# A change to a kernel

A Trainium2 kernel in raw Bass. Each change is traced through the code before it is run; then its result is given, and at the end why.

## The inputs

From the reference program:

~~~python
D_MODEL = 1024
BATCH = 1
SEQ = 256
DEPTH = 1
N_META = 16
HEAD_DIM = 64
SWA_Q_HEADS = D_MODEL // (2 * HEAD_DIM)
SWA_KV_HEADS = max(SWA_Q_HEADS // 4, 1)
SWA_GROUP = SWA_Q_HEADS // SWA_KV_HEADS
FOX_HEADS = D_MODEL // (2 * HEAD_DIM)
SWA_Q_W = SWA_Q_HEADS * HEAD_DIM
SWA_KV_W = SWA_KV_HEADS * HEAD_DIM
FOX_W = FOX_HEADS * HEAD_DIM
D_MIX = SWA_Q_W + FOX_W
OFF_QA = SWA_Q_W
OFF_KA = OFF_QA + SWA_KV_W
OFF_VA = OFF_KA + SWA_KV_W
OFF_QB = OFF_VA + FOX_W
OFF_KB = OFF_QB + FOX_W
OFF_VB = OFF_KB + FOX_W
D_PROJ = OFF_VB + FOX_HEADS
WINDOW = 128
BLOCK = 128
N_BUCKETS = 32
MAX_DISTANCE = 128
D_FF = -(-8 * D_MODEL // (3 * 256)) * 256
EPS = 1e-6
NEG_INF = -1e30
ROPE_THETA = 10000.0
NEG_INF_2 = -1e30
SWA_HEADS = 8
SWA_KV_HEADS_2 = 2
SWA_GROUP_2 = SWA_HEADS // SWA_KV_HEADS_2
SWA_HEAD_DIM = 64
SWA_WINDOW = 128
SWA_BLOCK = 128
MLA_HEADS = 8
MLA_Q_RANK = 256
MLA_KV_RANK = 128
MLA_NOPE_DIM = 64
MLA_ROPE_DIM = 32
MLA_V_DIM = 64
MLA_Q_BLOCK = 128
N_MOD = 6
def setup_inputs(seed=0):
    out = dict(first_inputs(seed))
    for name, value in second_inputs(seed + 1).items():
        if name != "x":
            out[name + "_2"] = value
    return out
def setup_inputs(seed=0):
    import zlib
    import numpy as np
    out = dict(_drawn_inputs(seed))
    spreads = {}
    factors = {'sinks': 8.0,
     'b_ada_2': 4.651,
     'swa_sink_2': 8.0,
     'mla_q_norm_2': 8.0,
     'mla_kv_norm_2': 8.0,
     'out_norm_swa_2': 102.644,
     'out_norm_mla_2': 106.204,
     'final_norm_2': 20.724,
     'w_peer_query_2': 5.998,
     'peer_sub_keys_2': 6.145,
     'peer_expert_u_2': 6.957,
     'peer_expert_v_2': 6.133}
    for name, (base, spread) in spreads.items():
        noise = np.random.default_rng([zlib.crc32(name.encode()), seed]).standard_normal(out[name].shape)
        drawn = base * np.exp(spread * noise) if base else spread * noise
        out[name] = __import__('jax').numpy.asarray(drawn.astype(out[name].dtype))
    for name, factor in factors.items():
        out[name] = (out[name] * factor).astype(out[name].dtype)
    return out
~~~

## The kernel

This version passes the check below. Parts that the changes do not touch are left out, as marked.

~~~python
from contextlib import ExitStack
import numpy as np
import concourse.bass as bass
from concourse import mybir
F32 = mybir.dt.float32
F32R = mybir.dt.float32r
U32 = mybir.dt.uint32
ALU = mybir.AluOpType
ACT = mybir.ActivationFunctionType
AX_X = mybir.AxisListType.X
P = 128
D = 1024
DC = D // P
SEQ = 256
META = 16
N1 = SEQ + META
N2 = SEQ
HEADS = 8
DH = 64
FF = 2816
FC = FF // P
EPS = 1e-6
NEG = -1e30
LOWEST = -3.0e38
WINDOW = 128
BUCKETS = 32
MAX_DISTANCE = 128
NOPE = 64
ROPE = 32
QK = NOPE + ROPE
QR_C = 2
KEYS = 128
TOPK = 16
PAIRS = HEADS * TOPK
TILE_COLS = [(0, P), (P, P), (2 * P, META)]
RING = 8
HIGHS = 4
LEAD = 3
N_QK1, N_V1, N_OUT, N_QK2, N_V2, N_QUERY, N_SUB = 13, 5, DC, 9, 1, 16, 2
N_FFN, N_DOWN, N_ADA = 2 * FC, FC, 6 * DC
# ... lines 41 to 43 left out
T_FFN = T_OUT1 + N_OUT
T_DOWN = T_FFN + N_FFN
# ... lines 46 to 48 left out
T_QUERY = T_OUT2 + N_OUT
T_SUB = T_QUERY + N_QUERY
T_UP = T_SUB + N_SUB
T_DOWN_E = T_UP + KEYS
T_END = T_DOWN_E + KEYS
assert T_UP % RING == 0
def split_of(t):
    assert not T_SUB <= t < T_UP
    return t if t < T_SUB else t - N_SUB
def tile_of(n):
    return n if n < T_SUB else n + N_SUB
VEC = {}
# ... lines 61 to 66 left out
N_VEC = _at
SLOT_HEAD = [c + 4 * half for c in range(4) for half in range(2)]
BIAS_OWN = (0, 255, 0, -127)
BIAS_PREV = (255, 255, P, -127)
BIAS_META1 = (510, 143, META + P, -127)
BIAS_META0 = (653, 143, META, -127)
BIAS_MM = (796, 31, 0, -15)
N_BIAS = 827
CONST = {}
# ... lines 76 to 81 left out
N_CONST = _at
def bucket_of(d):
    n = np.maximum(d, 0)
    exact = BUCKETS // 2
    nf = np.maximum(n, 1).astype(np.float32)
    large = exact + (np.log(nf / np.float32(exact)) / np.float32(np.log(MAX_DISTANCE / exact))
                     * np.float32(BUCKETS - exact)).astype(np.int32)
    return np.where(n < exact, n, np.minimum(large, BUCKETS - 1))
def shape_constants():
    out = np.zeros((P, N_CONST), np.float32)
    def put(name, a):
        at, n = CONST[name]
        assert a.shape[1] == n
        out[:a.shape[0], at:at + n] = a
    row = np.arange(P)
# ... lines 97 to 127 left out
    mask = np.zeros((HEADS, N_BIAS), np.float32)
    for at, n, d0, u0 in (BIAS_OWN, BIAS_PREV, BIAS_META1, BIAS_META0, BIAS_MM):
        d = d0 - (np.arange(n) + u0)
        hot[bucket_of(d), at + np.arange(n)] = 1.0
        dead = d < 0
        if (at, n, d0, u0) in (BIAS_OWN, BIAS_PREV):
            dead |= d >= WINDOW
        hot[:, at:at + n][:, dead] = 0.0
# ... lines 136 to 139 left out
def build(nc, x_t, weights, w_ada, cond_row, up_experts, down_experts, small, vectors, w_f, b_f, rel, const, scratch, out):
    ctx = ExitStack()
    with ctx:
        base = -(-nc.sbuf_base // 32) * 32
        top = [0]
        def put(name, shape, at=None, dt=F32):
            cols = int(np.prod(shape[1:]))
            if at is None:
                at = top[0]
                top[0] += cols
            return nc.alloc_sbuf_tensor_at(name, shape, dt, offset=base + 4 * at, align_bytes=4).ap()
        ring = put("ring", [P, RING, D])
        ring_low = put("ring_low", [P, RING, D], 0, F32R)
        w_high = put("w_high", [P, HIGHS, D], dt=F32R)
        x_at = top[0]
        x_both = put("x_both", [P, 2 * DC * N1 + P - META], dt=F32R)
        x_high = x_both[:, 0:DC * N1].rearrange("p (c n) -> p c n", n=N1)
# ... lines 157 to 160 left out
        eps = put("eps", [P, 1])
        ident = put("ident", [P, P])
        iota = put("iota", [P, P])
        ones = put("ones", [P, P])
        choice = put("choice", [P, 3, 2, PAIRS])
        gate_sum = put("gate_sum", [P, 2 * HEADS])
        choice_t = choice[:, :, :, :].rearrange("p k a n -> p k (a n)")
        arena = top[0]
        acts = put("acts", [P, KEYS, N2])
        assert base + 4 * top[0] <= nc.sbuf_usable_end
        end = top[0]
        top[0] = arena
        consts = put("consts", [P, N_CONST])
        def cst(name, rows=P):
            at, n = CONST[name]
            return consts[0:rows, at:at + n]
        squares = put("squares", [P, DC, N1])
        cond = put("cond", [P, D], top[0] - DC * N1)
        rstd = put("rstd", [P, N1])
        small_sb = put("small_sb", [P, QR_C * HEADS * QK + HEADS * (NOPE + DH)])
        w_f_sb = put("w_f_sb", [P, DC, HEADS])
        bf_sb = put("bf_sb", [P, 1])
        rel_sb = put("rel_sb", [P, HEADS])
        cum_q = put("cum_q", [P, 3, HEADS])
        stats = [put(f"stats{i}", [P, 16]) for i in range(2)]
        lin_at = top[0]
        lin_out = put("lin_out", [P, DC, N1])
        ada_slots = put("ada_slots", [P, 2, D], lin_at)
        ffn_at = top[0]
        qk = put("qk", [P, N_QK1, N1])
        k_mla = qk[:, 0:HEADS, 0:N2]
        v_nat = put("v_nat", [P, 3, N_V1 * P])
        score_at = top[0]
        probs_t = [put(f"probs_t{i}", [P, 3, 4 * P]) for i in range(2)]
        score = [put(f"score{i}", [P, 4, N1 + 2]) for i in range(2)]
        rope_tmp2 = put("rope_tmp2", [P, DC, N2], score_at)
        mixed_at = top[0]
        mixed = put("mixed", [P, DC, N1])
        f_work = put("f_work", [P, 6, N1], mixed_at)
        bias_at = top[0]
        bias1 = put("bias1", [P, HEADS, N1])
        bias_vec = put("bias_vec", [P, N_BIAS], top[0])
        bias0, biasm = put("bias0", [P, HEADS, N1 - P]), put("biasm", [P, HEADS, META])
        fox1, fox0, foxm = put("fox1", [P, HEADS, N1]), put("fox0", [P, HEADS, N1 - P]), put("foxm", [P, HEADS, META])
        assert top[0] <= end
        normed = put("normed", [P, DC, N1], bias_at)
        rope_q = put("rope_q", [P, 5, N2], bias_at + DC * N1)
        q_mla = put("q_mla", [P, HEADS, N2], bias_at + DC * N1 + 5 * N2)
        ffn_high = put("ffn_high", [P, FC, N1], ffn_at, F32R)
        ffn_low = put("ffn_low", [P, FC, N1], ffn_at + FC * N1, F32R)
        silu_sb = put("silu_sb", [P, 4, N1], ffn_at + 2 * FC * N1)
        assert ffn_at + 2 * FC * N1 + 4 * N1 <= bias_at + DC * N1 + 5 * N2 + DC * N2 and 2 * FC * N1 <= bias_at - ffn_at
        top[0] = arena + KEYS * N2 // 2
        keys_s = put("keys_s", [P, 2, 16, P])
        query_at = top[0]
        query = put("query", [P, 16, N2])
        spare = put("spare", [P, 16, P], query_at)
        cand = put("cand", [P, HEADS, TOPK * TOPK], query_at + 16 * P)
        cand2 = put("cand2", [P, HEADS, TOPK * TOPK], query_at)
        top_v, top_i, top_if = (put(n, [P, 16, TOPK]) for n in ("top_v", "top_i", "top_if"))
        best_v, best_i, best_a, best_f = (put(n, [P, HEADS, TOPK]) for n in ("best_v", "best_i", "best_a", "best_f"))
        assert top[0] <= end
        hot1 = put("hot1", [P, 2, 8, P], x_at)
        hot2 = put("hot2", [P, 2, 8, P], x_at + 16 * P)
        zeros = put("zeros", [P, 512], x_at + 4 * N1)
        psum = ctx.enter_context(nc.psum_tensor("psum", [P, 8, 512], F32))
        bank = [psum[:, b, :] for b in range(8)]
        flat = psum[:, :, :].rearrange("p b n -> p (b n)")
        names = """
# ... lines 230 to 233 left out
            cond_set ada_used mod_set
            scores_done scores_read max_set exp_done probs_set probs_turned probs_t_set
            attended mixed_set modulated resid_set silu_set ffn_act_set ffn_high_set ffn_low_set
            rot_done rope_set k_rope_set mla_up_done mla_up_set
# ... lines 238 to 241 left out
        s = {n: ctx.enter_context(nc.semaphore(n)) for n in names}
        landed = [ctx.enter_context(nc.semaphore(f"landed{i}")) for i in range(RING)]
        ada_landed = [ctx.enter_context(nc.semaphore(f"ada_landed{i}")) for i in range(2)]
        cond_landed = ctx.enter_context(nc.semaphore("cond_landed"))
        def vcol(name, j=0):
            at, n = VEC[name]
            assert j < n
            return vec[:, at + j:at + j + 1]
        R_F, R_QK1, R_V1 = 0, 1, 1 + N_QK1
        R_OUT1 = R_V1 + N_V1
        R_DOWN = R_OUT1 + DC
# ... lines 253 to 255 left out
        R_QUERY = R_OUT2 + DC
        units1 = [(kind, g, qt) for kind in (0, 1) for g in (0, 1) for qt in (0, 1, 2)]
        units2 = [(kind, g, qt) for kind in (2, 3) for g in (0, 1) for qt in (0, 1)]
        units = units1 + units2
        def shape_of(u):
            kind, _, qt = units[u]
            q0, nq = TILE_COLS[qt]
            if kind >= 2:
                return 0, N2, q0, nq
            return q0, N1 - q0, q0, nq
        def key_blocks(u):
            kind, _, qt = units[u]
            k0 = shape_of(u)[0]
            last = 3 if kind < 2 else 2
            first = qt if kind < 2 else 0
            return [(t, TILE_COLS[t][0] - k0, TILE_COLS[t][1]) for t in range(first, last)]
        flips = []
        for src, dst, rows in ((fox1, bias1, P), (fox0, bias0, P), (foxm, biasm, META)):
# ... lines 274 to 277 left out
        def has_sink(u):
            return units[u][0] in (0, 2)
# ... lines 280 to 295 left out
        def _(pool):
# ... lines 297 to 299 left out
            pool.wait_ge(s["norm_summed"], 1)
            pool.dma_start(cond[:, :], cond_row.partition_broadcast(P)).then_inc(cond_landed, 16)
            for j in range(2):
                pool.dma_start(ada_slots[:, j, :], w_ada[j]).then_inc(ada_landed[j], 16)
            pool.wait_ge(s["bias_vec_set"], 2)
            pool.dma_start(scratch, bias_vec[0:HEADS, :]).then_inc(s["bias_vec_stored"], 16)
            pool.wait_ge(s["bias_vec_stored"], 16)
            def rows(section, nq, nk):
                at, _, _, u0 = section
                return bass.AP(scratch.tensor, scratch.offset + at - u0 - (nq - 1), [[1, nq], [N_BIAS, HEADS], [1, nk]])
# ... lines 310 to 321 left out
            def second_distance(i, b):
                cols = choice_t[:, 1, bass.ds((i * 2 + b) * 8, 8)].unsqueeze(2).broadcast_to([P, 8, P])
                nc.gpsimd.tensor_tensor(hot2[:, b], iota[:, :].unsqueeze(1).broadcast_to([P, 8, P]), cols, ALU.subtract).then_inc(s["second_apart"], 1)
# ... lines 325 to 333 left out
        def _(act):
            steps = [0]
            def step(ins):
                steps[0] += 1
                ins.then_inc(s["scalar_step"], 1)
            def settle():
                act.wait_ge(s["scalar_step"], steps[0])
            act.dma_start(resid[:, :, :], x_t).then_inc(s["inputs_landed"], 16)
            act.dma_start(consts, const).then_inc(s["consts_landed"], 16)
            act.dma_start(vec[:, :], vectors).then_inc(s["consts_landed"], 16)
            act.dma_start(ident[:, :], const[:, 0:P]).then_inc(s["consts_landed"], 16)
            act.dma_start(iota[:, :], const[:, P:2 * P]).then_inc(s["consts_landed"], 16)
            act.dma_start(w_f_sb, w_f).then_inc(s["consts_landed"], 16)
# ... lines 347 to 349 left out
            def norm(k, src, chunks, n):
                nc.scalar.activation(squares[:, 0:chunks, 0:n], src, ACT.Square).then_inc(s["squared"], 1)
                act.wait_ge(s["norm_summed"], k)
                step(nc.scalar.activation(rstd[:, 0:n], bank[7][:, 0:n], ACT.Ln, bias=eps[:, 0:1], scale=1.0 / (chunks * P)))
                settle()
                nc.scalar.activation(rstd[:, 0:n], rstd[:, 0:n], ACT.Exp, scale=-0.5).then_inc(s["rstd_set"], 1)
            def high(t):
                n = split_of(t)
                act.wait_ge(landed[t % RING], 16 * (t // RING + 1))
                if n >= HIGHS:
                    act.wait_ge(s["tile_used"], tile_of(n - HIGHS) + 1)
                nc.scalar.activation(w_high[:, n % HIGHS, :], ring[:, t % RING, :], ACT.Copy).then_inc(s["high_set"], 1)
            next_high = [0]
            def high_to(t):
                while next_high[0] < t:
                    if not T_SUB <= next_high[0] < T_UP:
                        high(next_high[0])
                    next_high[0] += 1
            def x_highs(src, n, ready):
                for half in range(2):
                    ready(half)
                    c = slice(4 * half, 4 * half + 4)
                    nc.scalar.activation(x_high[:, c, 0:n], src[:, c, 0:n], ACT.Copy).then_inc(s["x_high_set"], 1)
            def evacuate(r, t, dst, src, scale=1.0, more=()):
                high_to(min(t + 1 + LEAD, T_SUB))
                act.wait_ge(s["tile_used"], t + 1)
                ins = nc.scalar.activation(dst, src, ACT.Copy, scale=scale)
                for d, f in more:
                    ins = nc.scalar.activation(d, f, ACT.Copy)
                ins.then_inc(s["proj_evacuated"], 1)
# ... lines 380 to 388 left out
            settle()
            step(nc.scalar.activation(f_work[0:HEADS, 2, :], f_work[0:HEADS, 1, :], ACT.Exp, scale=-1.0))
            settle()
            nc.scalar.activation(f_work[0:HEADS, 1, :], f_work[0:HEADS, 2, :], ACT.Ln, bias=ones[0:HEADS, 0:1]).then_inc(s["forget_exp"], 1)
            act.wait_ge(cond_landed, 16)
            nc.scalar.activation(cond[:, :], cond[:, :], ACT.Silu).then_inc(s["cond_set"], 1)
            for j in range(N_QK1):
                r = R_QK1 + j
                evacuate(r, T_QK1 + j, qk[:, j, :], bank[r % 4][:, 0:N1], scale=0.125 if j < 4 or 5 <= j < 9 else 1.0)
            for j in range(N_V1):
                r = R_V1 + j
                b = bank[r % 4][:, 0:3 * P].rearrange("p (t n) -> p t n", n=P)
                evacuate(r, T_V1 + j, v_nat[:, 0:2, j * P:(j + 1) * P], b[:, 0:2, :],
                         more=[(v_nat[0:META, 2, j * P:(j + 1) * P], b[0:META, 2, :])])
            for n, (_, dst, rows, cols) in enumerate(flips):
                act.wait_ge(s["bias_flipped"], n + 1)
                nc.scalar.activation(dst, bank[4 + n % 4][0:rows, 0:cols], ACT.Copy).then_inc(s["bias_taken"], 1)
            def exps(u):
                _, nk, _, nq = shape_of(u)
                n = nk + has_sink(u)
                act.wait_ge(s["max_set"], u + 1)
                for h in range(4):
                    ins = nc.scalar.activation(score[u % 2][0:nq, h, 0:n], score[u % 2][0:nq, h, 0:n], ACT.Exp,
                                               bias=stats[u % 2][0:nq, 4 + h:5 + h],
                                               accum_out=stats[u % 2][0:nq, 8 + h:9 + h])
                ins.then_inc(s["exp_done"], 1)
            def take_probs_t(u):
                nq = shape_of(u)[3]
                act.wait_ge(s["probs_turned"], u + 1)
                if u >= 2:
                    act.wait_ge(s["attended"], u - 1)
                for t, _, kn in key_blocks(u):
                    ins = nc.scalar.activation(
                        probs_t[u % 2][0:kn, t, :].rearrange("p (h q) -> p h q", q=P)[:, :, 0:nq],
                        bank[4 + t][0:kn, :].rearrange("p (h q) -> p h q", q=P)[:, :, 0:nq], ACT.Copy)
                ins.then_inc(s["probs_t_set"], 1)
            def attention(u0, u1):
                for u in range(u0, u1 + 1):
                    if u < u1:
                        exps(u)
                    if u > u0:
                        take_probs_t(u - 1)
            attention(0, len(units1))
            act.wait_ge(s["mixed_set"], len(units1))
            x_highs(mixed, N1, lambda half: None)
            for j in range(DC):
# ... lines 435 to 441 left out
            def loop_high(i, t):
                n = split_of(t)
                act.wait_ge(landed[t % RING], (i + t // RING + 1) * 16)
                act.wait_ge(s["tile_used"], i * RING + t - HIGHS + 1)
                nc.scalar.activation(w_high[:, n % HIGHS, :], ring[:, t % RING, :], ACT.Copy).then_inc(s["high_set"], 1)
            def silu(j, k):
                act.wait_ge(s["tile_used"], j * 2 + T_FFN + 2)
                nc.scalar.activation(silu_sb[:, k, :], bank[2 * k][:, 0:N1], ACT.Silu).then_inc(s["silu_set"], 1)
            def ffn_highs(j, at, k):
                act.wait_ge(s["ffn_act_set"], j + 1)
                nc.scalar.activation(ffn_high[:, at, :], silu_sb[:, k:k + 1, :], ACT.Copy).then_inc(s["ffn_high_set"], 1)
            def silu_pair(i, k):
                j = i * 4 + k
                unrolled = isinstance(i, int)
                for d in (0, 1):
                    loop_high(i, T_FFN + 2 * k + LEAD + d)
                if not (unrolled and i == 0):
                    act.wait_ge(s["ffn_low_set"], j - 3)
                silu(j, k)
                if not (unrolled and j == 0):
                    ffn_highs(j - 1, slice(j - 1, j) if unrolled else bass.ds(j - 1, 1), (k - 1) % 4)
            for k in range(4):
# ... lines 464 to 478 left out
            def add_shift(n, at):
                for c in range(DC):
                    act.wait_ge(s["modulated"], n * DC + c + 1)
                    ins = nc.scalar.activation(normed[:, c, 0:N2], normed[:, c, 0:N2], ACT.Identity,
                                               bias=modv[:, at + c:at + c + 1])
                    step(ins)
                settle()
                x_highs(normed, N2, lambda half: None)
# ... lines 487 to 506 left out
            attention(len(units1), len(units))
            act.wait_ge(s["mixed_set"], len(units))
            norm(8, mixed[:, 0:4, 0:N2], 4, N2)
            act.wait_ge(s["normed_set"], 7)
# ... lines 511 to 524 left out
            def gelu(e, at, k):
                act.wait_ge(s["tile_used"], e + T_UP + 1)
                nc.scalar.activation(acts[:, at, :], bank[4 + k][:, 0:N2].unsqueeze(1), ACT.Gelu).then_inc(s["gelu_set"], 1)
# ... lines 528 to 531 left out
            def gelus(first, last):
                with act.Fori(first, last) as i:
                    for k in range(RING):
                        loop_high(i, T_UP + k + LEAD)
                        e = i * RING + k
                        gelu(e, bass.ds(e, 1), k % 4)
            gelus(1, KEYS // RING // 2)
            act.wait_ge(s["topk_set"], 1)
            nc.scalar.activation(choice[:, 2], choice[:, 2], ACT.Exp).then_inc(s["gate_exp_set"], 1)
            gelus(KEYS // RING // 2, KEYS // RING)
            next_high[0] = T_DOWN_E + LEAD
# ... lines 543 to 552 left out
            def picked_highs(e, at):
                nc.scalar.activation(x_high[:, e % 4:e % 4 + 1, 0:N2] if isinstance(e, int) else e,
                                     acts[:, at, :], ACT.Copy).then_inc(s["picked_high_set"], 1)
# ... lines 556 to 575 left out
        def _(pe):
            def tile(t):
                pe.wait_ge(s["low_set"], split_of(t) + 1)
                return w_high[:, split_of(t) % HIGHS, :], ring_low[:, t % RING, :]
            def three(out, pairs):
                last = len(pairs) - 1
                for n, (wh, wl, xh, xl) in enumerate(pairs):
                    nc.tensor.matmul(out, wh, xh, start=(n == 0), stop=False)
                    nc.tensor.matmul(out, wh, xl, start=False, stop=False)
                    ins = nc.tensor.matmul(out, wl, xh, start=False, stop=(n == last))
                return ins
            def cut_cols(a, c):
                return a[:, c * P:(c + 1) * P]
            def sum_squares(k, chunks, n):
                pe.wait_ge(s["squared"], k)
                for c in range(chunks):
                    ins = nc.tensor.matmul(bank[7][:, 0:n], ones[:, :], squares[:, c, 0:n], start=(c == 0), stop=(c == chunks - 1))
                ins.then_inc(s["norm_summed"], 1)
            def bank_free(r):
                if r >= 4:
                    pe.wait_ge(s["proj_evacuated"], r - 3)
                return bank[r % 4]
            def linear(r, t, n):
                b = bank_free(r)
                high, low = tile(t)
                three(b[:, 0:n], [(cut_cols(high, c), cut_cols(low, c), x_high[:, c, 0:n], x_low[:, c, 0:n])
                                  for c in range(DC)]).then_inc(s["tile_used"], 1)
            def natural(r, t, tiles):
                b = bank_free(r)
                high, low = tile(t)
                for q, (q0, _) in enumerate(tiles):
                    at = [c * N1 + q0 for c in range(DC)]
                    ins = three(b[:, q * P:(q + 1) * P],
                                [(x_both[:, a:a + P], x_both[:, DC * N1 + a:DC * N1 + a + P], cut_cols(high, c), cut_cols(low, c))
                                 for c, a in enumerate(at)])
                ins.then_inc(s["tile_used"], 1)
            pe.wait_ge(s["ones_set"], 2)
            pe.wait_ge(s["consts_landed"], 16 * 8)
            hot = cst("bucket", BUCKETS)
            nc.tensor.matmul(bank[4][0:HEADS, 0:512], rel_sb[0:BUCKETS, :], hot[:, 0:512], start=True, stop=True)
            nc.tensor.matmul(bank[5][0:HEADS, 0:N_BIAS - 512], rel_sb[0:BUCKETS, :], hot[:, 512:N_BIAS],
                             start=True, stop=True).then_inc(s["bias_summed"], 1)
            sum_squares(1, DC, N1)
            pe.wait_ge(s["normed_set"], 2)
            for c in range(DC):
                ins = nc.tensor.matmul(bank[0][0:HEADS, 0:N1], w_f_sb[:, c, :], normed[:, c, :], start=(c == 0), stop=(c == DC - 1))
            ins.then_inc(s["forget_done"], 1)
            pe.wait_ge(s["x_low_set"], 2)
# ... lines 624 to 628 left out
            for n, (src, _, rows, cols) in enumerate(flips):
                if n >= 4:
                    pe.wait_ge(s["bias_taken"], n - 3)
                nc.tensor.matmul(bank[4 + n % 4][0:rows, 0:cols], cst("flip")[0:rows, P - rows:P], src, start=True, stop=True).then_inc(s["bias_flipped"], 1)
            pe.wait_ge(s["bias_taken"], len(flips))
            pe.wait_ge(s["cum_set"], 3)
            for t, (c0, n) in enumerate(TILE_COLS):
                ins = nc.tensor.transpose(bank[4][0:n, t * HEADS:(t + 1) * HEADS], f_work[0:HEADS, 5, c0:c0 + n], ident[0:HEADS, 0:HEADS])
            ins.then_inc(s["cum_turned"], 1)
            sel = cst("select", HEADS).rearrange("p (h n) -> p h n", n=P)
            for h in range(HEADS):
                if h >= 2:
                    pe.wait_ge(s["fox_tables_set"], h - 1)
                nc.tensor.matmul(bank[5 + h % 2][:, 0:N1], sel[:, h, :], f_work[0:HEADS, 5, :], start=True, stop=True).then_inc(s["cum_spread"], 1)
            def scores(u):
                kind, g, _ = units[u]
                k0, nk, q0, nq = shape_of(u)
                if u:
                    pe.wait_ge(s["scores_read"], u)
                for h in range(4):
                    c, half = 2 * g + h // 2, h % 2
                    rows = slice(half * DH, half * DH + DH)
                    if kind == 0:
                        lhs, rhs = qk[rows, c, q0:q0 + nq], qk[rows, 4, k0:k0 + nk]
                    elif kind == 1:
                        lhs, rhs = qk[rows, 5 + c, q0:q0 + nq], qk[rows, 9 + c, k0:k0 + nk]
                    elif kind == 2:
                        lhs, rhs = rope_q[rows, c, q0:q0 + nq], rope_q[rows, 4, k0:k0 + nk]
                    else:
                        lhs, rhs = q_mla[0:QK, 4 * g + h, q0:q0 + nq], k_mla[0:QK, 4 * g + h, k0:k0 + nk]
                    ins = nc.tensor.matmul(bank[h][0:nq, 0:nk], lhs, rhs, start=True, stop=True)
                ins.then_inc(s["scores_done"], 1)
            def turn_probs(u):
                nq = shape_of(u)[3]
                pe.wait_ge(s["probs_set"], u + 1)
                if u > 0:
                    pe.wait_ge(s["probs_t_set"], u)
                for t, k0, kn in key_blocks(u):
                    for h in range(4):
                        ins = nc.tensor.transpose(bank[4 + t][0:kn, h * P:h * P + nq], score[u % 2][0:nq, h, k0:k0 + kn], ident[0:nq, 0:nq])
                ins.then_inc(s["probs_turned"], 1)
            def attend(u):
                kind, g, _ = units[u]
                nq = shape_of(u)[3]
                pe.wait_ge(s["probs_t_set"], u + 1)
                if u > 0:
                    pe.wait_ge(s["mixed_set"], u)
                blocks = key_blocks(u)
                for h in range(4):
                    c, half = 2 * g + h // 2, h % 2
                    vc = half * DH if kind in (0, 2) else P + (2 * c + half) * DH
                    for n, (t, _, kn) in enumerate(blocks):
                        ins = nc.tensor.matmul(bank[7][half * DH:(half + 1) * DH, (h // 2) * P:(h // 2) * P + nq],
                                               v_nat[0:kn, t, vc:vc + DH], probs_t[u % 2][0:kn, t, h * P:h * P + nq],
                                               start=(n == 0), stop=(n == len(blocks) - 1))
                ins.then_inc(s["attended"], 1)
            def attention(u0, u1):
                for u in range(u0, u1 + 1):
                    if u < u1:
                        scores(u)
                    if u > u0:
                        turn_probs(u - 1)
                        attend(u - 1)
            pe.wait_ge(s["fox_tables_set"], HEADS)
            pe.wait_ge(s["proj_evacuated"], R_OUT1)
            attention(0, len(units1))
            pe.wait_ge(s["x_low_set"], 4)
            for j in range(DC):
                linear(R_OUT1 + j, T_OUT1 + j, N1)
            sum_squares(2, DC, N1)
            sum_squares(3, DC, N1)
            pe.wait_ge(s["x_low_set"], 6)
            def gate_up(i, k):
                for side in range(2):
                    t = T_FFN + 2 * k + side
                    pe.wait_ge(s["low_set"], i * RING + t + 1)
                    if side == 0 and not (isinstance(i, int) and i == 0):
                        pe.wait_ge(s["ffn_act_set"], i * 4 + k - 3)
                    three(bank[2 * k + side][:, 0:N1],
                          [(cut_cols(w_high[:, t % HIGHS, :], c), cut_cols(ring_low[:, t % RING, :], c), x_high[:, c, :], x_low[:, c, :])
                           for c in range(DC)]).then_inc(s["tile_used"], 1)
# ... lines 710 to 717 left out
            for j in range(DC):
                b = bank_free(R_DOWN + j)
                for f in range(FC):
                    n = j * FC + f
                    high, low = (cut_cols(a, n % DC) for a in tile(T_DOWN + n // DC))
                    nc.tensor.matmul(b[:, 0:N1], high, ffn_high[:, f, :], start=(f == 0), stop=False)
                    nc.tensor.matmul(b[:, 0:N1], high, ffn_low[:, f, :], start=False, stop=False)
                    ins = nc.tensor.matmul(b[:, 0:N1], low, ffn_high[:, f, :], start=False, stop=(f == FC - 1))
                    if n % DC == DC - 1:
                        ins.then_inc(s["tile_used"], 1)
# ... lines 728 to 735 left out
            for j in range(5):
                ins = nc.tensor.matmul(flat[:, j * N2:(j + 1) * N2], cst("rot64"), qk[:, j, 0:N2], start=True, stop=True)
            ins.then_inc(s["rot_done"], 1)
            nc.tensor.matmul(bank[4][:, 0:N2], cst("rot32"), qk[:, 8, 0:N2], start=True, stop=True).then_inc(s["rot_done"], 1)
            pe.wait_ge(s["rstd_set"], 6)
            sum_squares(7, 1, N2)
# ... lines 742 to 745 left out
            for h in range(HEADS):
                for c in range(QR_C):
                    ins = nc.tensor.matmul(flat[0:QK, h * N2:(h + 1) * N2], w_q[:, c, h * QK:(h + 1) * QK], normed[:, c, 0:N2],
                                           start=(c == 0), stop=(c == QR_C - 1))
            ins.then_inc(s["mla_up_done"], 1)
            pe.wait_ge(s["rope_set"], 2)
            pe.wait_ge(s["normed_set"], 6)
            for t in range(2):
                ins = nc.tensor.matmul(bank[4 + t][:, :], normed[:, 2, t * P:(t + 1) * P], w_kv[:, :, NOPE:NOPE + DH], start=True, stop=True)
            ins.then_inc(s["mla_up_done"], 1)
            pe.wait_ge(s["mla_up_set"], 1)
# ... lines 757 to 790 left out
            def up(i, k):
                t = T_UP + k
                pe.wait_ge(s["low_set"], i * RING + split_of(t) + 1)
                if k >= 4 or not isinstance(i, int):
                    pe.wait_ge(s["gelu_set"], i * RING + k - 3)
                high, low = w_high[:, split_of(t) % HIGHS, :], ring_low[:, t % RING, :]
                three(bank[4 + k % 4][:, 0:N2], [(cut_cols(high, c), cut_cols(low, c), x_high[:, c, 0:N2], x_low[:, c, 0:N2])
                                                 for c in range(DC)]).then_inc(s["tile_used"], 1)
# ... lines 799 to 809 left out
            def gate_matrices(i, b):
                pe.wait_ge(s["hot2_set"], i * 2 + b + 1)
                pe.wait_ge(s["hot1_scaled"], i * 2 + b + 1)
                if not isinstance(i, int):
                    pe.wait_ge(s["gates_used"], (i - 1) * 4 + b * 2 + 2)
                for q in range(8):
                    ins = nc.tensor.matmul(flat[:, b * 1024 + q * P:b * 1024 + (q + 1) * P], hot2[:, b, q, :], hot1[:, b, q, :], start=True, stop=True)
                ins.then_inc(s["gates_done"], 1)
# ... lines 818 to 826 left out
            def down(i, k):
                t = T_DOWN_E + k
                pe.wait_ge(s["low_set"], i * RING + split_of(t) + 1)
                pe.wait_ge(s["picked_low_set"], i * RING + k + 1)
                high, low = w_high[:, split_of(t) % HIGHS, :], ring_low[:, t % RING, :]
                xh, xl = x_high[:, k % 4, 0:N2], x_low[:, k % 4, 0:N2]
                for c in range(DC):
                    for w, x in ((high, xh), (high, xl), (low, xh)):
                        ins = nc.tensor.matmul(flat[:, c * N2:(c + 1) * N2], cut_cols(w, c), x, start=False, stop=False, skip_group_check=True)
                ins.then_inc(s["tile_used"], 1)
# ... lines 837 to 841 left out
        def _(dve):
            steps = [0]
            def step(ins):
                steps[0] += 1
                ins.then_inc(s["vector_step"], 1)
            def settle():
                dve.wait_ge(s["vector_step"], steps[0])
            def normalise(dst, src, gain, chunks, n, done=None, per=DC):
                for c in range(chunks):
                    ins = nc.vector.scalar_tensor_tensor(out=dst[:, c, 0:n], in0=src[:, c, 0:n], scalar=vcol(gain[0], gain[1] + c),
                                                         in1=rstd[:, 0:n], op0=ALU.mult, op1=ALU.mult)
                    if done is None:
                        step(ins)
                    elif c % per == per - 1:
                        ins.then_inc(s[done], 1)
            next_low = [0]
            def low(t):
                n = split_of(t)
                dve.wait_ge(s["high_set"], n + 1)
                nc.vector.tensor_tensor(ring_low[:, t % RING, :], ring[:, t % RING, :], w_high[:, n % HIGHS, :].bitcast(F32),
                                        ALU.subtract).then_inc(s["low_set"], 1)
            def low_to(t):
                while next_low[0] < t:
                    if not T_SUB <= next_low[0] < T_UP:
                        low(next_low[0])
                    next_low[0] += 1
            def loop_low(i, t):
                n = split_of(t)
                dve.wait_ge(s["high_set"], i * RING + n + 1)
                nc.vector.tensor_tensor(ring_low[:, t % RING, :], ring[:, t % RING, :], w_high[:, n % HIGHS, :].bitcast(F32),
                                        ALU.subtract).then_inc(s["low_set"], 1)
            def x_lows(k, src, n):
                for half in range(2):
                    dve.wait_ge(s["x_high_set"], 2 * k + half + 1)
                    c = slice(4 * half, 4 * half + 4)
                    nc.vector.tensor_tensor(x_low[:, c, 0:n], src[:, c, 0:n], x_high[:, c, 0:n].bitcast(F32), ALU.subtract).then_inc(s["x_low_set"], 1)
            next_ada = [0]
            def modulation(n):
                for j in range(next_ada[0], min(next_ada[0] + n, N_ADA)):
                    if j == 0:
                        dve.wait_ge(s["cond_set"], 1)
                    dve.wait_ge(ada_landed[j % 2], 16 * (j // 2 + 1))
                    w = ada_slots[:, j % 2, :]
                    nc.vector.tensor_tensor_reduce(w, w, cond[:, :], 1.0, 0.0, ALU.mult, ALU.add, modv[:, j:j + 1]).then_inc(s["ada_used"], 1)
                next_ada[0] = min(next_ada[0] + n, N_ADA)
            dve.wait_ge(s["bias_summed"], 1)
# ... lines 888 to 903 left out
            for t in (2, 1, 0):
                c0, n = TILE_COLS[t]
                if before is not None:
                    dve.wait_ge(s["cum_set"], 2 - t)
                nc.vector.tensor_tensor_scan(f_work[0:HEADS, 5, c0:c0 + n], f_work[0:HEADS, 4, c0:c0 + n], f_work[0:HEADS, 3, c0:c0 + n],
# ... lines 909 to 914 left out
            step(nc.vector.tensor_copy(cum_q[:, 0:2, :], bank[4][:, 0:2 * HEADS].rearrange("p (t h) -> p t h", h=HEADS)))
            step(nc.vector.tensor_copy(cum_q[0:META, 2, :], bank[4][0:META, 2 * HEADS:3 * HEADS]))
            settle()
            for h in range(HEADS):
                dve.wait_ge(s["cum_spread"], h + 1)
                b = bank[5 + h % 2]
                nc.vector.scalar_tensor_tensor(out=fox1[:, h, :], in0=b[:, 0:N1], scalar=cum_q[:, 0, h:h + 1], in1=cst("causal1"),
                                               op0=ALU.add, op1=ALU.add)
                nc.vector.scalar_tensor_tensor(out=fox0[:, h, :], in0=b[:, P:N1], scalar=cum_q[:, 1, h:h + 1], in1=cst("causal0"),
                                               op0=ALU.add, op1=ALU.add)
                nc.vector.scalar_tensor_tensor(out=foxm[0:META, h, :], in0=b[0:META, 2 * P:N1], scalar=cum_q[0:META, 2, h:h + 1],
                                               in1=cst("causalm", META), op0=ALU.add, op1=ALU.add).then_inc(s["fox_tables_set"], 1)
            def add_bias(u):
                kind, g, qt = units[u]
                _, nk, _, nq = shape_of(u)
                sc = score[u % 2]
                src = psum[0:nq, 0:4, 0:nk]
                dve.wait_ge(s["scores_done"], u + 1)
                if u >= 2:
                    dve.wait_ge(s["probs_turned"], u - 1)
                if has_sink(u):
                    at = VEC["sinks1" if kind == 0 else "sinks2"][0] + 4 * g
                    step(nc.vector.tensor_copy(sc[0:nq, :, nk:nk + 1], vec[0:nq, at:at + 4].unsqueeze(2)))
                    settle()
                if kind == 3:
                    ins = nc.vector.tensor_copy(sc[0:nq, :, 0:nk], src)
                else:
                    if kind == 2:
                        table = cst(f"band{1 - qt}").unsqueeze(1).broadcast_to([P, 4, N2])
                    else:
                        table = ((bias1, bias0, biasm), (fox1, fox0, foxm))[kind][qt][0:nq, 4 * g:4 * g + 4, :]
                    ins = nc.vector.tensor_tensor(sc[0:nq, :, 0:nk], src, table, ALU.add)
                ins.then_inc(s["scores_read"], 1)
                dve.wait_ge(s["scores_read"], u + 1)
                n = nk + has_sink(u)
                st = stats[u % 2]
                step(nc.vector.tensor_reduce(st[0:nq, 0:4], sc[0:nq, :, 0:n], AX_X, ALU.max))
                settle()
                nc.vector.tensor_scalar(st[0:nq, 4:8], st[0:nq, 0:4], -1.0, None, ALU.mult).then_inc(s["max_set"], 1)
            def divide(u):
                _, nk, _, nq = shape_of(u)
                st = stats[u % 2]
                dve.wait_ge(s["exp_done"], u + 1)
                step(nc.vector.reciprocal(st[0:nq, 12:16], st[0:nq, 8:12]))
                settle()
                nc.vector.tensor_tensor(score[u % 2][0:nq, :, 0:nk], score[u % 2][0:nq, :, 0:nk],
                                        st[0:nq, 12:16].unsqueeze(2).broadcast_to([nq, 4, nk]), ALU.mult).then_inc(s["probs_set"], 1)
            def take_mixed(u):
                kind, g, _ = units[u]
                _, _, q0, nq = shape_of(u)
                dve.wait_ge(s["attended"], u + 1)
                c = 4 * (kind % 2) + 2 * g
                nc.vector.tensor_copy(mixed[:, c:c + 2, q0:q0 + nq],
                                      bank[7][:, 0:2 * P].rearrange("p (c q) -> p c q", q=P)[:, :, 0:nq]).then_inc(s["mixed_set"], 1)
            def attention(u0, u1):
                for u in range(u0, u1 + 2):
                    if u < u1:
                        add_bias(u)
                        modulation(1)
                    if u0 < u < u1 + 1:
                        divide(u - 1)
                        modulation(2)
                    if u > u0 + 1:
                        take_mixed(u - 2)
            def add_normed(gain):
                normalise(lin_out, lin_out, (gain, 0), DC, N1)
                settle()
                nc.vector.tensor_tensor(resid[:, :, :], resid[:, :, :], lin_out, ALU.add).then_inc(s["resid_set"], 1)
            dve.wait_ge(s["bias_taken"], len(flips))
            low_to(T_OUT1 + LEAD)
            attention(0, len(units1))
            modulation(N_ADA)
            x_lows(1, mixed, N1)
# ... lines 988 to 1000 left out
            def ffn_lows(j, at, k):
                dve.wait_ge(s["ffn_high_set"], j + 1)
                nc.vector.tensor_tensor(ffn_low[:, at, :], silu_sb[:, k:k + 1, :], ffn_high[:, at, :].bitcast(F32), ALU.subtract).then_inc(s["ffn_low_set"], 1)
            def gate_pair(i, k):
                j = i * 4 + k
                unrolled = isinstance(i, int)
                for d in (0, 1):
                    loop_low(i, T_FFN + 2 * k + LEAD + d)
                dve.wait_ge(s["silu_set"], j + 1)
                nc.vector.tensor_tensor(silu_sb[:, k, :], silu_sb[:, k, :], bank[2 * k + 1][:, 0:N1], ALU.mult).then_inc(s["ffn_act_set"], 1)
                if not (unrolled and j == 0):
                    ffn_lows(j - 1, slice(j - 1, j) if unrolled else bass.ds(j - 1, 1), (k - 1) % 4)
            for k in range(4):
# ... lines 1014 to 1024 left out
            def modulate(n, scale_at):
                for c in range(DC):
                    nc.vector.scalar_tensor_tensor(out=normed[:, c, 0:N2], in0=resid[:, c, 0:N2],
                                                   scalar=modv[:, scale_at + c:scale_at + c + 1],
                                                   in1=rstd[:, 0:N2], op0=ALU.mult, op1=ALU.mult).then_inc(s["modulated"], 1)
# ... lines 1030 to 1080 left out
            def relief():
                since[0] += 1
                if since[0] % 5 == 0 and next_low[0] < T_UP + KEYS // 2:
                    low_to(next_low[0] + 1)
# ... lines 1085 to 1116 left out
                def pairs(k):
                    return choice[:, k, tt, :].rearrange("p (h k) -> p h k", k=TOPK)
# ... lines 1119 to 1152 left out
            def hot_rows(i, b):
                cols = choice_t[:, 0, bass.ds((i * 2 + b) * 8, 8)].unsqueeze(2).broadcast_to([P, 8, P])
                nc.vector.tensor_tensor(hot1[:, b], iota[:, :].unsqueeze(1).broadcast_to([P, 8, P]), cols, ALU.is_equal).then_inc(s["hot1_set"], 1)
                dve.wait_ge(s["second_apart"], i * 2 + b + 1)
                nc.vector.tensor_scalar(hot2[:, b], hot2[:, b], 0.0, None, ALU.is_equal).then_inc(s["hot2_set"], 1)
            def apply_gates(i, b):
                dve.wait_ge(s["gates_done"], i * 2 + b + 1)
                for half in range(2):
                    a = acts[:, :, bass.ds((i * 2 + b) * 8 + half * 4, 4)]
                    nc.vector.tensor_tensor(a, a, bank[2 * b + half].rearrange("p (t n) -> p n t", n=P), ALU.mult).then_inc(s["gates_used"], 1)
# ... lines 1163 to 1170 left out
            def picked_lows(e, at, k):
                dve.wait_ge(s["picked_high_set"], e + 1)
                nc.vector.tensor_tensor(x_low[:, k:k + 1, 0:N2], acts[:, at, :], x_high[:, k:k + 1, 0:N2].bitcast(F32),
                                        ALU.subtract).then_inc(s["picked_low_set"], 1)
# ... lines 1175 to 1196 left out
def tiles_of(w):
    k, m = w.shape
    return w.reshape(k // P, P, m // P, P).transpose(2, 1, 0, 3).reshape(m // P, P, k)
def column(v):
    return v.reshape(-1, P).T
def kernel(x, meta_tokens, rel_bias, ln_pre_mix, ln_post_mix, ln_pre_ffn, ln_post_ffn, w_in, b_forget,
# ... lines 1203 to 1243 left out
    aps = {n: nc.dram_tensor(n, a.shape, F32, kind="ExternalInput").ap() for n, a in arrays.items()}
    scratch = nc.dram_tensor("bias_scratch", [HEADS, N_BIAS], F32, kind="Internal").ap()
    out = nc.dram_tensor("out_t", [P, DC, N2], F32, kind="ExternalOutput").ap()
# ... lines 1247 to 1252 left out
~~~

## The check

Each version is built for the chip and then run in the instruction-level simulator with its race detector on. The run must end, and the outputs must be finite and agree with the reference within bounds. A version can fail by a data race, a semaphore race, a deadlock, NaN or inf, wrong values, a read of memory that it has not written, or a refusal by the build. The simulator fills memory that was never written with NaN and refuses most reads of bytes that still belong to an earlier tile. The race detector takes semaphore waits and drains, with what follows from them, as order. Queue order serves between TensorE's matmuls and transposes, except in the row-tile case below; on another engine it does not order a compute instruction's write after an earlier compute instruction's read, whatever the distance. It also counts as data races, when nothing orders them, two engines on one PSUM bank and 32-partition quadrant, reads included; two matmuls from different row tiles of one tiling mode into one bank and quadrant; and two Pool instructions in which different Q7 cores both read or both write the same 16 partitions, the cores being counted from each operand's start partition. A wait on an engine's compute instruction covers its earlier compute instructions. Most reads of SBUF or PSUM bytes last written under another tensor's name are refused, padding included.

## Change 1, to the kernel above

~~~diff
--- before.py
+++ after.py
@@ -174,8 +174,9 @@
         def cst(name, rows=P):
             at, n = CONST[name]
             return consts[0:rows, at:at + n]
+        squares_at = top[0]
         squares = put("squares", [P, DC, N1])
-        cond = put("cond", [P, D], top[0] - DC * N1)
+        cond = put("cond", [P, D], top[0] - D)
         rstd = put("rstd", [P, N1])
         small_sb = put("small_sb", [P, QR_C * HEADS * QK + HEADS * (NOPE + DH)])
         w_f_sb = put("w_f_sb", [P, DC, HEADS])
@@ -192,7 +193,7 @@
         v_nat = put("v_nat", [P, 3, N_V1 * P])
         score_at = top[0]
         probs_t = [put(f"probs_t{i}", [P, 3, 4 * P]) for i in range(2)]
-        score = [put(f"score{i}", [P, 4, N1 + 2]) for i in range(2)]
+        score = [put("score0", [P, 4, N1 + 2]), put("score1", [P, 4, N1 + 2]), put("score2", [P, 4, N1 + 2], squares_at)]
         rope_tmp2 = put("rope_tmp2", [P, DC, N2], score_at)
         mixed_at = top[0]
         mixed = put("mixed", [P, DC, N1])
@@ -202,6 +203,7 @@
         bias_vec = put("bias_vec", [P, N_BIAS], top[0])
         bias0, biasm = put("bias0", [P, HEADS, N1 - P]), put("biasm", [P, HEADS, META])
         fox1, fox0, foxm = put("fox1", [P, HEADS, N1]), put("fox0", [P, HEADS, N1 - P]), put("foxm", [P, HEADS, META])
+        print("free", end - top[0], end-bias_at)
         assert top[0] <= end
         normed = put("normed", [P, DC, N1], bias_at)
         rope_q = put("rope_q", [P, 5, N2], bias_at + DC * N1)
@@ -408,7 +410,7 @@
                 n = nk + has_sink(u)
                 act.wait_ge(s["max_set"], u + 1)
                 for h in range(4):
-                    ins = nc.scalar.activation(score[u % 2][0:nq, h, 0:n], score[u % 2][0:nq, h, 0:n], ACT.Exp,
+                    ins = nc.scalar.activation(score[u % 3][0:nq, h, 0:n], score[u % 3][0:nq, h, 0:n], ACT.Exp,
                                                bias=stats[u % 2][0:nq, 4 + h:5 + h],
                                                accum_out=stats[u % 2][0:nq, 8 + h:9 + h])
                 ins.then_inc(s["exp_done"], 1)
@@ -643,7 +645,7 @@
             def scores(u):
                 kind, g, _ = units[u]
                 k0, nk, q0, nq = shape_of(u)
-                if u:
+                if u not in (0, len(units1)):
                     pe.wait_ge(s["scores_read"], u)
                 for h in range(4):
                     c, half = 2 * g + h // 2, h % 2
@@ -665,7 +667,7 @@
                     pe.wait_ge(s["probs_t_set"], u)
                 for t, k0, kn in key_blocks(u):
                     for h in range(4):
-                        ins = nc.tensor.transpose(bank[4 + t][0:kn, h * P:h * P + nq], score[u % 2][0:nq, h, k0:k0 + kn], ident[0:nq, 0:nq])
+                        ins = nc.tensor.transpose(bank[4 + t][0:kn, h * P:h * P + nq], score[u % 3][0:nq, h, k0:k0 + kn], ident[0:nq, 0:nq])
                 ins.then_inc(s["probs_turned"], 1)
             def attend(u):
                 kind, g, _ = units[u]
@@ -683,9 +685,10 @@
                                                start=(n == 0), stop=(n == len(blocks) - 1))
                 ins.then_inc(s["attended"], 1)
             def attention(u0, u1):
+                scores(u0)
                 for u in range(u0, u1 + 1):
-                    if u < u1:
-                        scores(u)
+                    if u + 1 < u1:
+                        scores(u + 1)
                     if u > u0:
                         turn_probs(u - 1)
                         attend(u - 1)
@@ -927,11 +930,11 @@
             def add_bias(u):
                 kind, g, qt = units[u]
                 _, nk, _, nq = shape_of(u)
-                sc = score[u % 2]
+                sc = score[u % 3]
                 src = psum[0:nq, 0:4, 0:nk]
                 dve.wait_ge(s["scores_done"], u + 1)
-                if u >= 2:
-                    dve.wait_ge(s["probs_turned"], u - 1)
+                if u >= 3:
+                    dve.wait_ge(s["probs_turned"], u - 2)
                 if has_sink(u):
                     at = VEC["sinks1" if kind == 0 else "sinks2"][0] + 4 * g
                     step(nc.vector.tensor_copy(sc[0:nq, :, nk:nk + 1], vec[0:nq, at:at + 4].unsqueeze(2)))
@@ -957,7 +960,7 @@
                 dve.wait_ge(s["exp_done"], u + 1)
                 step(nc.vector.reciprocal(st[0:nq, 12:16], st[0:nq, 8:12]))
                 settle()
-                nc.vector.tensor_tensor(score[u % 2][0:nq, :, 0:nk], score[u % 2][0:nq, :, 0:nk],
+                nc.vector.tensor_tensor(score[u % 3][0:nq, :, 0:nk], score[u % 3][0:nq, :, 0:nk],
                                         st[0:nq, 12:16].unsqueeze(2).broadcast_to([nq, 4, nk]), ALU.mult).then_inc(s["probs_set"], 1)
             def take_mixed(u):
                 kind, g, _ = units[u]
~~~

### Trace

1. The hunks in order.
 - Layout: `squares_at` marks where `squares` begins. `cond` moves from the first 1024 columns of `squares` to its last 1024.
 - `score` becomes three tensors; `score2` lies at `squares_at`.
 - A build-time `print` is added.
 - `exps`, `turn_probs`, `add_bias` and `divide` index `score[u % 3]`; `stats` and `probs_t` stay at `u % 2`.
 - `scores` drops its wait for u = 12 as well as u = 0.
 - PE `attention` issues `scores(u0)` first and then `scores(u + 1)` in each trip, one unit ahead (banks 0 to 3).
 - `add_bias` waits on `probs_turned` at u - 2 from u = 3, in place of u - 1 from u = 2.

2. Layout in columns. `squares` has 8 * 272 = 2176. `score2` has 4 * 274 = 1096, so it covers 0 to 1095. `cond` at `top[0] - D` covers 1152 to 2175. The two are disjoint by 56 columns. An explicit `at` does not advance `top[0]`, so later tensors do not move through it. The score list adds two tensors to the bump as before. The total is unchanged, and `end` is set before the `print`.

3. Does the moved `cond` collide with `squares`? Pool waits `pool.wait_ge(s["norm_summed"], 1)` before its DMA. That increment sits on the last matmul reading `squares`, and PE had waited on `squared`. ACT's Silu waits `cond_landed`, and DVE waits `cond_set`. All of `cond` is written under its own name before it is read. The next overwrite comes from a later `norm`, after `modulation(N_ADA)`: DVE runs `x_lows(1, ...)` after it, PE waits `x_low_set` 4, and ACT's output evacuations wait `tile_used`. That chain covers every `cond` read.

4. Does `score2` collide with `squares`? Its first write is `add_bias(2)`, after `scores_done` >= 3; that PE increment comes after `sum_squares(1)`, so ACT's write and PE's reads of `squares` are covered. Units 2, 5, 8 and 11 use it in the first attention. Norms 2 and 3 follow it: ACT waits `mixed_set` 12, which follows `attend(11)` and so `turn_probs(11)`. In the second attention units 14 and 17 use it; `add_bias(14)` waits `scores_done` 15, after PE's `sum_squares(7, ...)`. `norm(8, ...)` waits `mixed_set` 20. Each norm writes the chunks that its sum then reads, so no stale name is read there. ACT's norms between the attentions sit partly in left-out lines, as do some DVE lines; no printed line touches `squares` inside either attention.

5. Slot reuse. `add_bias(u)` overwrites unit u - 3. At u = 3, `probs_turned` >= 1 means unit 0 has been transposed. At u = 7 the wait is 5, covering unit 4. At u = 12 it is 10, covering unit 9, also slot 0; u = 14 waits 12, unit 11, slot 2. The last, u = 19, waits 17, unit 16, slot 1. The transposes themselves follow `probs_set`, hence `divide` and `exps` of that unit. Units 0, 1 and 2 write three different slots without a turn wait. The reuse distance matches the wait.

6. `stats` keeps two slots while the wait is weaker: can unit u overwrite what unit u - 2 still reads? Columns 4:8 are read by ACT in `exps(u - 2)`; DVE waited `exp_done` >= u - 1 in `divide(u - 2)`, which precedes `add_bias(u)`. ACT's accumulator write to 8:12 in `exps(u)` waits `max_set` u + 1, whose DVE instruction comes after the reciprocal of u - 2; a wait on it covers that earlier read.

 Columns 12:16 remain: the multiply of `divide(u - 2)` reads them and the reciprocal of `divide(u)` writes them, both on DVE, where queue order does not serve. `add_bias(u)` stands between, with `settle()` after its `tensor_reduce`. That waits for an instruction later than the multiply, and so covers it. Columns 0:4: the `tensor_scalar` of u - 2 is covered by `settle()` in `divide(u - 2)`. The old wait was not needed for `stats`.

7. PSUM banks 0 to 3. Trip 0: `scores(0)` without a wait, then `scores(1)` behind `scores_read` >= 1, raised by DVE's read of unit 0. Trip u: `scores(u + 1)` waits u + 1, the read of unit u. DVE reads all four banks in that one instruction, so neither an overwrite nor an engine conflict remains. Trip 11 issues no scores, and trip 12 only turns and attends unit 11. Every unit is scored once: 0 to 11, then 12 to 19.

 The dropped wait at u = 12 asked for `scores_read` 12. `turn_probs(11)` waited `probs_set` 12, from DVE after `add_bias(11)`, so it was already implied. Later users of banks 0 to 3 have their own waits, partly in left-out lines, and the dropped value could not order them.

 Row tiles: bank h always takes the half h % 2 in kinds 0 to 2, and consecutive units are separated by `scores_read`. The Trainium skill's PSUM page says bank accesses need guarding by bank and quadrant; that wait is the guard.

8. Deadlock, by hand.
 - PE trip 0 needs `add_bias(0)`, which needs only `scores(0)`.
 - DVE trip 1: `add_bias(1)` takes `scores_done` 2; `divide(0)` takes `exp_done` 1, raised by ACT after `max_set` 1.
 - PE trip 1: `scores(2)` takes `scores_read` 2, then `turn_probs(0)` takes `probs_set` 1, and `attend(0)` takes `probs_t_set` 1 from ACT trip 1.
 - DVE trip 2: `add_bias(2)` takes `scores_done` 3, then `divide(1)`, then `take_mixed(0)` on `attended` 1.
 - DVE trip 3: `scores_done` 4 comes from PE trip 2, before that trip's turn; `probs_turned` 1 from PE trip 1.
 - Middle trip 6: PE `scores(7)` needs `add_bias(6)`, which needs `scores(6)` from PE trip 5 and `probs_turned` 4 from PE trip 4. `attend(5)` needs `mixed_set` 5, `take_mixed(4)` in DVE trip 6, which needs `attended` 5 from PE trip 5.
 - Last: PE trip 12 turns 11 on `probs_set` 12; DVE trip 13 takes mixed 11.
 No cycle forms, since every need points to an earlier trip or an earlier place in the same one.

9. Data. `exps`, `divide` and `turn_probs` all use u % 3, as `add_bias` does. Width nk + 1 is at most 273 of 274. For kind 0 the sink column is written into the new slot before the maximum is taken. The operands stay SBUF and PSUM fp32 of the same shapes, and the PE transposes still start at partition 0. ACT's order is unchanged: `exps(u)` waits `max_set` u + 1, and `take_probs_t(u - 1)` its turn. `rope_tmp2` spans 2048 columns from `score_at`, inside the 3072 of `probs_t`, so it misses the score buffers.

10. Weighing. No fault stands. The riskiest new access is `score2` over `squares`, beside `cond`; the disjoint columns of step 2 and `dve.wait_ge(s["scores_done"], u + 1)` close it. The next riskiest is the two-slot `stats`, closed by `settle()` in `add_bias`. What remains is a use of `squares` in left-out lines. The forecast is a pass.

Verdict before the run: it passes the check (chance of passing: 93 in 100).

### Result

The version passed the check.

## Why change 1 passed

A near version failed with a data race:

~~~text
RaceCondition: Single-core race (core 0)
WRITE(score2_82) without proper synchronization with prior op READ(cond_65) which is DVE instruction #112, but this WRITE is only synchronized with DVE instructions through #108.
Prior Instruction I-6769 : DVE TENSOR_TENSOR_REDUCE wait:S[ada_landed0]>=160 out=[dt.float32@ada_slots_75_set:[[2048, 128], [1, 1024]], dt.float32@modv_55_set+18:[[48, 128], [1, 1]]] in=[dt.float32@ada_slots_75_set:[[2048, 128], [1, 1024]], dt.float32@cond_65_set:[[1024, 128], [1, 1024]], 0, 1] isa_opcode=174 verify=True op_name=TENSOR_TENSOR_REDUCE rd1_en=True subdim=0 shape=CustomDveShape.TTSS imm2=0.0 row=1 perf_max=0 stateful=False 
[cut]
~~~

From that version to this one:

~~~diff
--- before.py
+++ after.py
@@ -177,5 +177,5 @@
         squares_at = top[0]
         squares = put("squares", [P, DC, N1])
-        cond = put("cond", [P, D], top[0] - DC * N1)
+        cond = put("cond", [P, D], top[0] - D)
         rstd = put("rstd", [P, N1])
         small_sb = put("small_sb", [P, QR_C * HEADS * QK + HEADS * (NOPE + DH)])
~~~

The tightest spot is `score2`, placed at `squares_at` and taking 4 * 274 = 1096 columns, while `cond` is still read by `modulation` inside the attention loop. The line that keeps it right is `cond = put("cond", [P, D], top[0] - D)`. `squares` has 8 * 272 = 2176 columns, so `cond` fills 1152 to 2175 and `score2` fills 0 to 1095, leaving 56 columns between them.

The near version kept `top[0] - DC * N1`, which put `cond` on columns 0 to 1023, all inside `score2`. Its message names that pair: a write to `score2_82` against a read of `cond_65` by DVE instruction #112, the `TENSOR_TENSOR_REDUCE` of `modulation`, with the write ordered only through #108. The wait `ada_landed0` >= 160 makes it j = 18. The message does not print the writer. It is likely the sink copy or another score write in `add_bias`.

Even with every read ordered, a score written there would have destroyed `cond` values still needed for later j (not run).

The rule comes from the stated check and the message: a write must be ordered after an earlier read of the same bytes, and on DVE queue order does not do this.

On a chip. No chip run of this version is shown, and a pass in the simulator leaves that open.

The trace in hindsight. The forecast was right. Step 2 decided it: columns 0 to 1095 against 1152 to 2175, "disjoint by 56 columns", which recounts correctly. The near version's race confirms that this separation carries the change. Recounted: the `probs_turned` waits 1, 5, 10, 12 and 17 in step 5, the trips in step 8, and 2048 against 3072 columns in step 9. Steps 3, 4 and 7 rested partly on left-out lines; the pass settles for the simulator the doubt in step 10 about other uses of `squares`, and the weaker `stats` ordering of step 6.

To carry over. When an added buffer is laid over an old region, list every other tensor placed in that region and still read during the new buffer's life, and compare their column ranges, because queue order on DVE does not protect a read from a later write.
